# A change to a kernel

A Trainium2 kernel in raw Bass. Each change is traced through the code before it is run; then its result is given, and at the end why.

## The inputs

From the reference program:

~~~python
D_MODEL = 1024
BATCH = 1
SEQ = 4096
DEPTH = 1
CHUNK = 64
N_MIXERS = 4
HEAD_DIM = 64
W_MIX = D_MODEL
N_HEADS = W_MIX // HEAD_DIM
N_KV_HEADS = 4
KV_W = N_KV_HEADS * HEAD_DIM
SWA_WINDOW = 128
SWA_PREV_CHUNKS = SWA_WINDOW // CHUNK - 1
CHUNK_PREV = 8
REL_CLIP = 128
CONV_WIDTH = 3
N_MEM = 256
MEM_HEADS = 4
MEM_HEAD_DIM = 128
MEM_W = MEM_HEADS * MEM_HEAD_DIM
BRANCH_W = W_MIX + MEM_W
DECAY_LORA = 64
ICLR_LORA = 64
RWKV_HEADS = N_HEADS
RWKV_HEAD_DIM = HEAD_DIM
GN_EPS = 64e-5
NORM_EPS = 1e-6
NEG_INF = -1e30
P_A = 3 * W_MIX
P_B = W_MIX + 2 * KV_W
P_C = 3 * W_MIX
P_D = 3 * W_MIX + DECAY_LORA + ICLR_LORA
P_MIX = (P_A, P_B, P_C, P_D)
kernel_name = 'interleaved_chunk_causal_hybrid_trunk'
_drawn_inputs = setup_inputs
def setup_inputs(seed: int = 0) -> dict:
    key = jax.random.key(seed)
    ks = jax.random.split(key, 26)
    f32 = jnp.float32
    def nrm(k, shape, scale):
        return jax.random.normal(k, shape, f32) * scale
    n_a, n_b, n_c, n_d = _n_of(0), _n_of(1), _n_of(2), _n_of(3)
    extra = BRANCH_W + MEM_W
    return {
        'x': nrm(ks[0], (BATCH, SEQ, D_MODEL), 1.0),
        'mem': nrm(ks[1], (BATCH, N_MEM, D_MODEL), 1.0),
        'pre_norm': 1.0 + nrm(ks[2], (DEPTH, D_MODEL), 0.1),
        'post_norm': 1.0 + nrm(ks[3], (DEPTH, D_MODEL), 0.1),
        'mem_norm': 1.0 + nrm(ks[4], (DEPTH, D_MODEL), 0.1),
        'w_mem_kv': nrm(ks[5], (DEPTH, D_MODEL, 2 * MEM_W), D_MODEL ** -0.5),
        'w_out': nrm(ks[6], (DEPTH, BRANCH_W, D_MODEL), BRANCH_W ** -0.5),
        'w_in_a': nrm(ks[7], (n_a, D_MODEL, P_A + extra), D_MODEL ** -0.5),
        'conv_a': nrm(ks[8], (n_a, CONV_WIDTH, W_MIX), CONV_WIDTH ** -0.5),
        'w_in_b': nrm(ks[9], (n_b, D_MODEL, P_B + extra), D_MODEL ** -0.5),
        'sinks_b': nrm(ks[10], (n_b, N_HEADS), 1.0),
        'w_in_c': nrm(ks[11], (n_c, D_MODEL, P_C + extra), D_MODEL ** -0.5),
        'relbias_c': nrm(ks[12], (n_c, N_HEADS, 2 * REL_CLIP + 1), 0.5),
        'w_in_d': nrm(ks[13], (n_d, D_MODEL, P_D + extra), D_MODEL ** -0.5),
        'mu_d': jax.random.uniform(ks[14], (n_d, P_D), f32, 0.0, 1.0),
        'w0_d': jax.random.uniform(ks[15], (n_d, W_MIX), f32, -2.0, 4.0),
        'w2_d': nrm(ks[16], (n_d, DECAY_LORA, W_MIX), DECAY_LORA ** -0.5),
        'a0_d': nrm(ks[17], (n_d, W_MIX), 0.5),
        'a2_d': nrm(ks[18], (n_d, ICLR_LORA, W_MIX), ICLR_LORA ** -0.5),
        'kk_d': 0.85 + nrm(ks[19], (n_d, W_MIX), 0.1),
        'ka_d': 1.0 + nrm(ks[20], (n_d, W_MIX), 0.1),
        'rk_d': nrm(ks[21], (n_d, W_MIX), 0.1),
        'lnw_d': 1.0 + nrm(ks[22], (n_d, W_MIX), 0.1),
        'lnb_d': nrm(ks[23], (n_d, W_MIX), 0.02),
    }
def setup_inputs(seed=0):
    import zlib
    import numpy as np
    out = dict(_drawn_inputs(seed))
    spreads = {}
    factors = {'mem_norm': 7.083}
    for name, (base, spread) in spreads.items():
        noise = np.random.default_rng([zlib.crc32(name.encode()), seed]).standard_normal(out[name].shape)
        drawn = base * np.exp(spread * noise) if base else spread * noise
        out[name] = __import__('jax').numpy.asarray(drawn.astype(out[name].dtype))
    for name, factor in factors.items():
        out[name] = (out[name] * factor).astype(out[name].dtype)
    return out
~~~

## The kernel

This version passes the check below. Parts that the changes do not touch are left out, as marked.

~~~python
from contextlib import ExitStack
import concourse.bass as bass
from concourse import mybir
P = 128
D = 1024
SEQ = 4096
T = 512
NT = SEQ // T
SUB = T // P
KT = D // P
HK = KT // 2
CONV = 3
HALO = CONV - 1
MH = 4
HD = 128
NM = 256
# ... lines 17 to 19 left out
HALF = 512
EPS = 1e-6
SCALE = HD ** -0.5
MACROS = NT // 2
PAIRS = 20
PRODUCTS = 7
ALL_PAIRS = MACROS * PAIRS
# ... lines 27 to 36 left out
R1, R5, R6, R3, R7, R2, R4, M0 = range(PRODUCTS + 1)
# ... lines 38 to 41 left out
OUT = MACROS
OUT_PAIRS = NT * SUB // 2
LAST_PAIR = ALL_PAIRS + OUT_PAIRS - 1
OUT_STEPS = [(ALL_PAIRS + j, r) for j in range(OUT_PAIRS) for r in range(PRODUCTS)]
HB = MH // 2
BLOCK = (HK + HB) * P
# ... lines 48 to 51 left out
SUMS_MACRO = MACROS - 2
SUMS_AFTER = list(range(8, 8 + 2 * HK + 1, 2))
SUMS_AT = [PRODUCTS * i + 13 for i in SUMS_AFTER[:HK]]
# ... lines 55 to 60 stand in the diff
SCORE_AT = [34 + 79 * n // (HEADS - 1) for n in range(HEADS)]
TURN_AT = [s + 3 for s in SCORE_AT]
WEIGH_AT = [s + 4 for s in SCORE_AT]
# ... lines 64 to 66 left out
for _p, _r in ORDER:
    UNIT_OF[_p, _r] = len(UNIT_OF) + len(KV_UNIT)
    _s = (_p - (MACROS - 1) * PAIRS) * PRODUCTS + _r
    if _s in KV_AT:
        for _h in range(2):
            KV_UNIT[KV_AT.index(_s), _h] = len(UNIT_OF) + len(KV_UNIT)
# ... lines 73 to 115 left out
def seven_to(p):
    return p + 1 - DIRECT
def hop_count(m, r):
    return (R2, M0, R3, R5, R6, R7, R4).index(r) + 1 if m == 0 else m * PRODUCTS + r + 1
def trunk(nc, x, x_t, mem, mem_x, in_gains, post_g, conv, w_in, w_kv, w_conv, w_mem, out):
# ... lines 121 to 125 left out
    with ExitStack() as ctx:
        base = -(-nc.sbuf_base // 64) * 64
        KB = 1024
        def at(name, offset, shape, dt=f32):
            return nc.alloc_sbuf_tensor_at(name, [P] + list(shape), dt, offset=base + offset)
# ... lines 131 to 136 left out
        X_AT = 140 * KB
# ... lines 138 to 140 left out
        M_AT = Z_AT + 4 * (HALO + T) * 4
        mix = at("mix", M_AT, [4, T])
        U_AT = M_AT + 8 * KB
# ... lines 144 to 155 left out
        C_AT = S_AT + 4 * KB
# ... lines 157 to 166 left out
        ysq = at("ysq", C_AT + 1440, [2, 2])
# ... lines 168 to 172 left out
        y_bias = at("y_bias", C_AT + 1632, [1])
# ... lines 174 to 180 left out
        k_lo = at("k_lo", X_AT + 4 * KB, [MH, NM], f32r)
        probs = at("probs", X_AT + 8 * KB, [2, SUB, NM])
        pt_hi = at("pt_hi", X_AT + 16 * KB, [MT, T], f32r)
        pt_lo = at("pt_lo", X_AT + 20 * KB, [MT, T], f32r)
        v_hi = at("v_hi", X_AT + 24 * KB, [MT, MH * HD], f32r)
        v_lo = at("v_lo", X_AT + 28 * KB, [MT, MH * HD], f32r)
        q_hi = at("q_hi", 136 * KB, [T], f32r)
        q_lo = at("q_lo", 138 * KB, [T], f32r)
# ... lines 189 to 191 left out
        mw_split = [at("mw_split0", S_AT, [2, HALF], f32r), at("mw_split1", 136 * KB, [2, HALF], f32r)]
        out_slots = [at("out_slot0", Q_AT, [2, BLOCK], f32r), at("out_slot1", 122 * KB, [2, BLOCK], f32r),
                     at("out_slot2", 112 * KB, [2, BLOCK], f32r)]
# ... lines 195 to 203 stand in the diff
        bank_a = [psum[:, 0, :], psum[:, 1, :]]
        bank_x = psum[:, 2, :]
        bank_b = psum[:, 3, :]
        rs_kept = nc.dram_tensor("rs_kept", [NT + 1, T], f32, kind="Internal").ap()
        spread_rs = [psum[:, 4, :], psum[:, 5, :]]
        kv_out = psum[:, 5, 0:NM]
        v_out = psum[:, 6:8, :]
# ... lines 211 to 217 stand in the diff
        sums_kept = nc.dram_tensor("sums_kept", [4, P, HK, HALF], f32, kind="Internal").ap()
        mw_kept = nc.dram_tensor("mw_kept", [PRODUCTS, HB, P, 2, HALF], f32, kind="Internal").ap()
        g_kept = nc.dram_tensor("g_kept", [NT * SUB, 2, P, HK + HB, P], f32, kind="Internal").ap()
# ... lines 221 to 256 left out
        hop_lo_done = sem("hop_lo_done")
        s1_done = sem("s1_done")
        p5_done = sem("p5_done")
        u2_done = sem("u2_done")
        c12_done = sem("c12_done")
        c22_done = sem("c22_done")
# ... lines 263 to 284 left out
        mw_stream_dma = [sem(f"mw_stream_dma{n}") for n in range(HB)]
        mw_used = sem("mw_used")
        first_mixed = sem("first_mixed")
# ... lines 288 to 303 left out
        ysq_done = sem("ysq_done")
        ysd_done = sem("ysd_done")
# ... lines 306 to 311 left out
        y_gained = sem("y_gained")
        bias_done = sem("bias_done")
# ... lines 314 to 330 left out
        def raw_used(eng, p, x):
            if p < DIRECT:
                eng.wait_ge(first_unit_lo, FIRST_UNITS.index((p, x)) + 1)
# ... lines 334 to 339 left out
        def mix_free(eng, p, tile):
            if p == ALL_PAIRS:
                eng.wait_ge(g_kept_dma, 32 * 4 * MACROS)
            else:
                eng.wait_ge(y_final, 2 * (p - ALL_PAIRS) - 1 + tile)
# ... lines 345 to 358 left out
        def temp(p, r):
            return mix[:, OF[r], :] if p >= ALL_PAIRS else TEMP[r]
# ... lines 361 to 366 left out
        def temp_free(eng, p, r):
            kind = kind_of(p)
            if kind in "qcy":
                eng.wait_ge({R3: c12_done, R7: c22_done, R2: c11_done}[r], seven_to(p))
# ... lines 371 to 380 left out
        def zb_free(eng, p):
            m = p // PAIRS
            if kind_of(p) == "q":
                if row_of(p) > FIRST_Q:
                    eng.wait_ge(q_kept_dma, 16 * (2 * m + 1))
                elif m < MACROS - 1:
# ... lines 387 to 394 left out
                eng.wait_ge(q_kept_dma, 16 * count("q", p))
            else:
                eng.wait_ge(m_kept_dma, 16 * 2)
# ... lines 398 to 404 stand in the diff
            if tile == NT:
                return mem_x.rearrange("(p c) d -> p c d", c=NM // P)[:, c, :]
            return x[tile * T:(tile + 1) * T, :].rearrange("(p c) d -> p c d", c=SUB)[:, c, :]
        @block.sync
        def _(sp):
# ... lines 410 to 433 left out
            def load_stream(j, r):
                n = STREAM.index((j, r))
                for k in range(HB):
                    if n:
                        sp.wait_ge(mw_used, HB * (n - 1) + k + 1)
                    sp.dma_start(mw_stream[:, k, :, :].bitcast(f32), mw_kept[r, k]).then_inc(mw_stream_dma[k], 16)
# ... lines 440 to 472 left out
            for p, r in ORDER[:UNITS0]:
# ... lines 474 to 480 left out
                if r == R4 and p in X_AFTER:
                    sp.wait_ge(hop_lo_done, PRODUCTS)
# ... lines 483 to 503 left out
            for m in range(1, MACROS):
                for i in range(PAIRS):
                    p = m * PAIRS + i
                    for r in range(PRODUCTS):
# ... lines 508 to 523 left out
                        if now == 2:
                            sp.wait_ge(hop_lo_done, (m + 1) * PRODUCTS)
# ... lines 526 to 552 left out
                        if now == (PAIRS - 1) * PRODUCTS + R1:
                            sp.wait_ge(tap0_done, 4 * 4 * MACROS)
                            sp.wait_ge(halo_out, 2 * 4 * MACROS)
                            load_stream(0, R5)
                        if now == (PAIRS - 1) * PRODUCTS + R5:
                            sp.wait_ge(hop_lo_done, OUT * PRODUCTS + R1 + 1)
                            load_out(R6)
                        if now == (PAIRS - 1) * PRODUCTS + R6:
                            sp.wait_ge(hop_lo_done, OUT * PRODUCTS + R5 + 1)
# ... lines 562 to 566 left out
                                load_raw(ALL_PAIRS, x)
                    if i in X_AFTER and m + 1 < MACROS:
                        sp.wait_ge(hop_lo_done, (m + 1) * PRODUCTS)
# ... lines 570 to 580 stand in the diff
                if j:
                    load_stream(j, R3)
                if j + 1 < OUT_PAIRS:
                    for x in (X21, X11, X12):
                        load_raw(ALL_PAIRS + j + 1, x)
                load_stream(j, R2)
# ... lines 587 to 593 stand in the diff
            n = NT * SUB - 1
            for half in range(2):
                part = slice(half * HALF, (half + 1) * HALF)
                sp.wait_ge(y_final, n + half + 1)
                sp.dma_start(out[n * P:(n + 1) * P, part], x_res[n % XP][:, part]).then_inc(out_last, 16)
            sp.wait_ge(out_last, 32)
        @block.gpsimd
        def _(pool):
# ... lines 602 to 604 left out
            pool.memset(eps[:], EPS).then_inc(consts_set, 1)
# ... lines 606 to 610 left out
            def load_row(tile, c):
                if tile == 2 and c == 0:
                    pool.wait_ge(first_unit_lo, len(FIRST_UNITS))
                pool.wait_ge(squared, SUB * tile + c)
                pool.dma_start(row[:], rows_of(tile, c)).then_inc(row_dma, 16)
            def spread_wide(tile, n=T):
                pool.wait_ge(rs_done, tile + 1)
                pool.dma_start(rs_kept[tile, 0:n].rearrange("(p c) -> p c", p=P), tok_rs[:, tile % 2, 0:n // P]).then_inc(rs_out_dma, 16)
                pool.wait_ge(rs_out_dma, 16 * (tile - 1))
                pool.wait_ge(normed, KT * tile)
                pool.dma_start(rs_wide[:, 0:n], rs_kept[tile, 0:n].partition_broadcast(P)).then_inc(rs_wide_dma, 16)
# ... lines 622 to 636 stand in the diff
                m, i, kind = p // PAIRS, row_of(p), kind_of(p)
                if kind == "q":
                    pool.wait_ge(c12_done, seven_to(p))
                    pool.wait_ge(c22_done, seven_to(p))
                    pool.wait_ge(c11_done, seven_to(p))
                    pool.wait_ge(copied, count("qcy", p) + 1)
                    pool.dma_start(kept_as(q_kept, m, i - FIRST_Q), zb[:, :, HALO:]).then_inc(q_kept_dma, 16)
                if kind == "m":
                    pool.wait_ge(silu_done, silu_count(p, R4))
                    pool.dma_start(kept_as(m_kept, m, i), zb[:, :, HALO:] if p == 1 else mix[:]).then_inc(m_kept_dma, 16)
                if kind == "g":
                    group = (i - FIRST_C) // 4
                    pool.wait_ge(gated, 4 * (count("g", p) + 1))
                    for f in range(2):
                        pool.dma_start(g_kept[2 * SUB * m:2 * SUB * (m + 1), group // 2, :, group % 2 * 2 + f, :].rearrange("s p n -> p s n"),
                                       flat(mix[:, 2 * f:2 * f + 2, :]).rearrange("p (s n) -> p s n", n=P)).then_inc(g_kept_dma, 16)
# ... lines 653 to 657 left out
            def out_sums_in(k):
                if k:
                    pool.wait_ge(sums_kept_dma, 16 * k)
                else:
                    pool.wait_ge(mw_lo, HB * PRODUCTS)
# ... lines 663 to 667 left out
            def memory_rows_in(k):
# ... lines 669 to 672 left out
                for tile in range(2):
                    pool.dma_start(out_sums[:, 2 * tile:2 * tile + 2, :], w_mem[tile, :, k:MH:HB, :]).then_inc(mw_raw_dma, 16)
# ... lines 675 to 677 left out
            for p in range((MACROS - 1) * PAIRS):
# ... lines 679 to 681 left out
                for step in range(PRODUCTS * i, PRODUCTS * (i + 1)):
                    if m == SUMS_MACRO and step in MW_AT:
                        memory_rows_out(MW_AT.index(step))
                        if MW_AT.index(step) == PRODUCTS - 1:
# ... lines 686 to 688 left out
                if m == SUMS_MACRO and i in SUMS_AFTER:
                    k = SUMS_AFTER.index(i)
                    if k:
                        out_sums_out(k - 1)
                    if k < HK:
# ... lines 694 to 703 stand in the diff
                    if step == WEIGH_AT[n] + 1:
                        keep_gated(n)
            keep(ALL_PAIRS - 1)
            def load_residual(n):
                if n >= XP:
                    pool.wait_ge(out_dma[n % XP], 16 * (n // XP))
# ... lines 710 to 716 stand in the diff
                pool.wait_ge(y_final, n + 1)
                pool.dma_start(out[n * P:(n + 1) * P, :], x_res[n % XP][:]).then_inc(out_dma[n % XP], 16)
                if n + 2 < NT * SUB:
                    load_residual(n + 2)
            for n in range(XP):
                pool.wait_ge(out_dma[n], 16 * len(range(n, NT * SUB - 1, XP)))
        @block.scalar
        def _(act):
            def square(tile, c):
                if tile < 2:
                    src = first_rows[:, tile, c, :]
                    act.wait_ge(first_row_dma[tile][c], 16)
                else:
                    src = row[:]
                    act.wait_ge(row_dma, 16 * (SUB * (tile - 2) + c + 1))
                    act.wait_ge(sd_done, tile - 1)
                nc.scalar.activation(src, src, ACT.Square, accum_out=tok_sq[:, tile % 2, c:c + 1]).then_inc(squared, 1)
            def root(tile, n=T):
                act.wait_ge(squared, SUB * tile + n // P)
                if tile >= 2:
                    act.wait_ge(rs_done, tile - 1)
                nc.scalar.activation(tok_sd[:, tile % 2, 0:n // P], tok_sq[:, tile % 2, 0:n // P], ACT.Sqrt,
                                     scale=1.0 / D, bias=eps[:]).then_inc(sd_done, 1)
            def build_hi(u, src):
# ... lines 741 to 751 left out
                nc.scalar.activation(dst, src, ACT.Copy).then_inc(w_hi, 1)
# ... lines 753 to 770 left out
            def operand_hi(m, r):
                if m:
                    act.wait_ge(unit_done, UNIT_OF[m * PAIRS - 1, r] + 1)
                elif r in (R6, R7, R4):
                    act.wait_ge(first_done, {R6: 12, R7: 14, R4: 16}[r])
                if m == OUT:
                    act.wait_ge(stage_dma[r % 2], 16 * (r // 2 + 1))
                elif r == R1:
                    act.wait_ge(normed, normed_for(m, "11"))
                elif r == R5:
                    act.wait_ge(t_made, 4 * m + 1)
                elif r == R6:
                    act.wait_ge(t_made, 4 * m + 2)
                elif r == R3:
                    act.wait_ge(normed, normed_for(m, "22"))
                elif r == R2:
                    act.wait_ge(normed, normed_for(m, "21"))
                elif r == R7:
                    act.wait_ge(t_made, 4 * m + 3)
                elif r == R4:
                    act.wait_ge(t_made, 4 * m + 4)
                nc.scalar.activation(hop_hi[:, r, :, :], (OUT_OF if m == OUT else Y_OF)[r], ACT.Copy).then_inc(hop_hi_done, 1)
            def evacuate(p, r):
                m, kind, a = p // PAIRS, kind_of(p), bank_a[p % 2]
                if r in (R1, R5, R6):
# ... lines 796 to 804 stand in the diff
                if r == R1:
                    if DIRECT < p < ALL_PAIRS:
                        temp_free(act, p - 1, R2)
                    nc.scalar.activation(temp(p, R2), a, ACT.Copy).then_inc(s1_done, 1)
                elif r == R5:
                    if DIRECT < p < ALL_PAIRS:
                        temp_free(act, p - 1, R7)
                    nc.scalar.activation(temp(p, R7), bank_x, ACT.Copy).then_inc(p5_done, 1)
                elif r == R6:
# ... lines 814 to 823 stand in the diff
                elif r == R4 and kind == "y":
                    mix_free(act, p, 1)
                    nc.scalar.activation(mix[:, OF[r], :], a, ACT.Copy).then_inc(copied, 1)
                if kind in "mg" and r in (R3, R7, R2, R4):
# ... lines 828 to 831 left out
                    if r == R4:
                        if kind == "g" and conv_group(p):
                            act.wait_ge(gated, 4 * conv_group(p))
                        dst, src = (st[:] if kind == "g" else mix[:, OF[r], :]), a
                    else:
                        act.wait_ge({R3: c12_done, R7: c22_done, R2: c11_done}[r], seven_to(p))
# ... lines 838 to 840 left out
            def keys_values(b):
                act.wait_ge(unit_done, KV_UNIT[b, 1] + 1)
                if b < MH:
                    nc.scalar.activation(k_hi[:, b, :], kv_out, ACT.Copy).then_inc(kv_hi_done, 1)
                elif b == KV_BLOCKS - 1:
                    nc.scalar.activation(flat(v_hi[:]), flat(v_out), ACT.Copy).then_inc(kv_hi_done, 1)
            def memory_rows_hi(n):
# ... lines 848 to 857 left out
                nc.scalar.activation(mw_split[n % 2][:, 0, :], src, ACT.Copy).then_inc(mw_hi, 1)
            def query(n):
# ... lines 860 to 864 left out
                nc.scalar.activation(q_hi[:], q_raw[n % 2], ACT.Copy).then_inc(q_hi_done, 1)
            def soften(n):
# ... lines 867 to 869 left out
                for s in range(SUB):
                    nc.scalar.activation(probs[:, n % 2, s, :], scores[:, s, :], ACT.Exp, scale=SCALE, bias=nmax[:, s:s + 1],
                                         accum_out=rsum[:, s:s + 1]).then_inc(exp_done, 1)
            def turned(n):
# ... lines 874 to 876 left out
                for a in range(MT):
                    nc.scalar.activation(pt_hi[:, a, :], probs_t[:, a, :], ACT.Copy).then_inc(pt_hi_done, 1)
            def attention(step):
# ... lines 880 to 884 left out
                for n in range(HEADS):
                    if step == SCORE_AT[n] + 1:
                        if n + 1 < HEADS:
# ... lines 888 to 895 stand in the diff
                if step + 1 in KV_AT:
                    for half in range(2):
                        kv_hi(KV_AT.index(step + 1), half)
            def first_units_hi(x):
                for p in range(DIRECT):
                    raw_landed(act, p, x)
                    nc.scalar.activation(first_unit(p, x)[0], raw(p, x), ACT.Copy).then_inc(first_unit_hi, 1)
            def first_outputs(n):
                p, f, t, bank = first_output(n)
                act.wait_ge(first_done, (5 if n < 4 else 9) + n)
                dst = mix[:, 2 * f + t, :] if p == 0 else zb[:, 2 * f + t, HALO:]
# ... lines 907 to 913 left out
            for half in range(2):
                two = slice(2 * half, 2 * half + 2)
                act.wait_ge(normed, 2 * half + 2)
                nc.scalar.activation(hop_hi[:, R1, two, :], Y11[:, two, :], ACT.Copy).then_inc(first_hop_hi, 1)
# ... lines 918 to 925 left out
            nc.scalar.activation(hop_hi[:, R6, :, :], Y12, ACT.Copy).then_inc(hop_hi_done, 1)
# ... lines 927 to 932 left out
            operand_hi(0, R6)
# ... lines 934 to 937 left out
            operand_hi(0, R7)
            first_outputs(6)
            first_outputs(7)
            operand_hi(0, R4)
            for p in range(DIRECT, ALL_PAIRS):
                m, i = divmod(p, PAIRS)
                for r in range(PRODUCTS):
                    step = i * PRODUCTS + r
# ... lines 946 to 953 stand in the diff
                    if i == PAIRS - 1 and m + 1 < OUT and r in (R1, R5, R3, R7, R4):
                        operand_hi(m + 1, {R1: R1, R5: R5, R3: R6, R7: R3, R4: R7}[r])
                    if i == PAIRS - 1 and m + 1 == OUT and r in (R1, R5, R7, R2):
                        operand_hi(OUT, {R1: R1, R5: R5, R7: R6, R2: R3}[r])
                    if m == SUMS_MACRO and step in MW_AT:
                        memory_rows_hi(MW_AT.index(step))
                    if m and step == R1:
                        operand_hi(m, R2)
                    if m and step == R6:
                        operand_hi(m, R4)
# ... lines 964 to 973 stand in the diff
                p = ALL_PAIRS + n // 2
                if n == 0:
                    act.wait_ge(q_lo_done, HEADS)
                if n % 2 == 0:
                    act.wait_ge(c12_done, seven_to(p))
                    act.wait_ge(c11_done, seven_to(p))
                else:
                    act.wait_ge(copied, count("qcy", p) + 1)
                    act.wait_ge(c22_done, seven_to(p))
                if n >= 2:
# ... lines 984 to 990 stand in the diff
                                     bias=eps[:]).then_inc(ysd_done, 1)
# ... lines 992 to 1007 stand in the diff
            act.wait_ge(ysq_done, NT * SUB + 1)
            act.wait_ge(bias_done, 1)
            act.wait_ge(yrs_done, NT * SUB - 2)
            nc.scalar.activation(ysd[:, 1:2], ysq[:, 1, 1:2], ACT.Sqrt, scale=1.0 / D, bias=y_bias[:]).then_inc(ysd_done, 1)
        @block.vector
        def _(dve):
            def inverse(tile, n=T):
                dve.wait_ge(sd_done, tile + 1)
                if tile >= 4:
                    dve.wait_ge(rs_out_dma, 16 * (tile - 3))
                rs = tok_rs[:, tile % 2, :]
                nc.vector.reciprocal(rs[:, 0:n // P], tok_sd[:, tile % 2, 0:n // P]).then_inc(rs_done, 1)
                if tile >= 2:
                    return
                dve.wait_ge(rs_done, tile + 1)
                for c in range(n // P):
                    nc.vector.tensor_scalar(diag_of(tile)[:, c * P:(c + 1) * P], ident[:], rs[:, c:c + 1], None,
                                            ALU.mult).then_inc(diag_done, 1)
            def norm(tile, k):
# ... lines 1027 to 1032 left out
                nc.vector.scalar_tensor_tensor(out=y, in0=y, scalar=gains[:, 0, k:k + 1], in1=spread_rs[tile] if tile < 2 else rs_wide[:],
                                               op0=ALU.mult, op1=ALU.mult).then_inc(normed, 1)
            def token_sum(m, n):
# ... lines 1036 to 1038 left out
                elif n == 1:
                    dve.wait_ge(normed, normed_for(m, "22"))
                    dve.wait_ge(hop_lo_done, hop_count(m, R5))
# ... lines 1042 to 1045 left out
                else:
                    dve.wait_ge(hop_lo_done, hop_count(m, R2))
# ... lines 1048 to 1072 left out
            def operand_lo(m, r):
                dve.wait_ge(hop_hi_done, hop_count(m, r))
                nc.vector.tensor_tensor(hop_lo[:, r, :, :], (OUT_OF if m == OUT else Y_OF)[r], hop_hi[:, r, :, :].bitcast(f32),
                                        ALU.subtract).then_inc(hop_lo_done, 1)
# ... lines 1077 to 1149 left out
            def add(p, r):
                kind = kind_of(p)
                dve.wait_ge(unit_done, UNIT_OF[p, r] + 1)
                if r == R3:
                    dve.wait_ge(u2_done, seven_to(p))
                    src, done = bank_x, c12_done
                elif r == R7:
                    dve.wait_ge(p5_done, seven_to(p))
                    src, done = bank_a[p % 2], c22_done
                else:
                    dve.wait_ge(s1_done, seven_to(p))
                    src, done = bank_b, c11_done
                dst = temp(p, r)
                if kind in "qc":
                    if r == R3:
                        zb_free(dve, p)
# ... lines 1166 to 1172 stand in the diff
                kind, n, group = kind_of(p), OF[r], conv_group(p)
                if r != R4:
                    src = temp(p, r)
                elif kind == "g":
                    src = st[:]
                else:
                    dve.wait_ge(unit_done, UNIT_OF[p, R4] + 1)
                    src = bank_a[p % 2]
                if kind == "g":
                    dve.wait_ge(silu_done, 4 * count("mg", p) + ORDER_OF[r])
                    dve.wait_ge(b_used, 4 * group + ORDER_OF[r])
                elif r != R4:
                    dve.wait_ge({R3: c12_done, R7: c22_done, R2: c11_done}[r], seven_to(p))
                if kind == "u":
                    dst, done = zb[:, n, HALO:], z_done
                    if r == R4:
                        dve.wait_ge(copied, count("qcy", p))
                else:
                    dst, done = mix[:, n, :], (b_used if kind == "b" else gated)
                    if kind == "b":
                        dve.wait_ge(tap0_done, 4 * group + n + 1)
                nc.vector.tensor_tensor(dst, src, dst, ALU.mult).then_inc(done, 1)
            def convolve(p, n):
# ... lines 1196 to 1206 left out
                nc.vector.tensor_scalar(z[:, 0:HALO], halo, 1.0, None, ALU.mult).then_inc(halo_in, 1)
                if n % 2:
                    dve.wait_ge(halo_in, k)
                    nc.vector.tensor_scalar(z_halo[:, j, :], z[:, T:T + HALO], 1.0, None, ALU.mult).then_inc(halo_out, 1)
# ... lines 1211 to 1217 left out
                nc.vector.tensor_scalar(dst, z[:, 2:2 + T], w[:, 2:3], None, ALU.mult).then_inc(tap2_done, 1)
                dve.wait_ge(tap2_done, k + 1)
                nc.vector.scalar_tensor_tensor(out=dst, in0=z[:, 1:1 + T], scalar=w[:, 1:2], in1=dst,
                                               op0=ALU.mult, op1=ALU.add).then_inc(tap1_done, 1)
                dve.wait_ge(tap1_done, k + 1)
                dve.wait_ge(halo_in, k + 1)
                nc.vector.scalar_tensor_tensor(out=dst, in0=z[:, 0:T], scalar=w[:, 0:1], in1=dst,
                                               op0=ALU.mult, op1=ALU.add).then_inc(tap0_done, 1)
# ... lines 1226 to 1228 left out
            def row_maxima(n):
# ... lines 1230 to 1234 left out
                nc.vector.tensor_scalar(nmax[:], rmax[:], -SCALE, None, ALU.mult).then_inc(nmax_done, 1)
            def soften(n):
# ... lines 1237 to 1239 left out
                for s in range(SUB):
                    row = probs[:, n % 2, s, :]
                    nc.vector.tensor_scalar(row, row, rinv[:, s:s + 1], None, ALU.mult).then_inc(probs_done, 1)
# ... lines 1243 to 1247 left out
            def gate(n):
# ... lines 1249 to 1252 left out
                nc.vector.tensor_tensor(gated_mem[:, n % 2, :], mem_o, m_raw[n % 2], ALU.mult).then_inc(mem_gated, 1)
# ... lines 1254 to 1269 left out
            def memory(p, r, step):
                if 13 <= step < 15:
                    dve.wait_ge(rs_wide_dma, 16 * (NT - 1))
                    dve.wait_ge(mem_dma, 16)
                    for k in range(HK * (step - 13), HK * (step - 13) + HK):
                        y = mem_in[:, k, :]
                        nc.vector.scalar_tensor_tensor(out=y, in0=y, scalar=gains[:, 1, k:k + 1], in1=rs_wide[:, 0:NM],
                                                       op0=ALU.mult, op1=ALU.mult).then_inc(normed, 1)
# ... lines 1278 to 1286 left out
            def first_units_lo(x):
                for p in range(DIRECT):
                    hi, lo = first_unit(p, x)
                    dve.wait_ge(first_unit_hi, FIRST_UNITS.index((p, x)) + 1)
# ... lines 1291 to 1315 left out
            nc.vector.tensor_tensor(hop_lo[:, R6, :, :], Y12, hop_hi[:, R6, :, :].bitcast(f32),
                                    ALU.subtract).then_inc(hop_lo_done, 1)
# ... lines 1318 to 1324 left out
            operand_lo(0, R6)
# ... lines 1326 to 1328 left out
            operand_lo(0, R7)
            operand_lo(0, R4)
            for p in range(DIRECT, ALL_PAIRS):
                m, i = divmod(p, PAIRS)
                kind = kind_of(p)
                for r in range(PRODUCTS):
                    step = i * PRODUCTS + r
# ... lines 1336 to 1343 stand in the diff
                    if r == R1 and p and kind_of(p - 1) == "g":
                        use(p - 1, R4)
                    if kind in "ub":
                        if r in (R3, R7, R2, R4):
# ... lines 1348 to 1353 stand in the diff
                        convolve(p, r - R1 + 1)
                    ahead(m, step)
                    if m == SUMS_MACRO:
                        for k, first in enumerate(SUMS_AT):
                            if first <= step < first + 4:
                                out_sum(k, step - first)
                        if step - 1 in MW_AT:
# ... lines 1361 to 1368 stand in the diff
                        if r in (R6, R7):
                            token_sum(m + 1, {R6: 1, R7: 2}[r])
                    if m and step == R1:
                        operand_lo(m, R7)
                    if m and step == R5:
                        operand_lo(m, R2)
                        token_sum(m, 3)
                    if m and step == R3:
                        operand_lo(m, R4)
                    if m + 1 < MACROS:
                        for half, (squares, roots, norms) in enumerate(prefetch_steps(m)):
# ... lines 1380 to 1385 stand in the diff
                            token_sum(m + 1, 0)
                    if m + 1 == MACROS:
                        memory(p, r, step)
            def finish(n):
                one = slice(n % 2, n % 2 + 1)
                y, row = flat(mix[:, n % 2 * 2:n % 2 * 2 + 2, :]), x_res[n % XP][:]
                dve.wait_ge(ysd_done, n + 1)
# ... lines 1393 to 1396 left out
                nc.vector.scalar_tensor_tensor(out=y, in0=y, scalar=yrs[:, one], in1=post_gain[:],
                                               op0=ALU.mult, op1=ALU.mult).then_inc(y_scaled, 1)
                dve.wait_ge(x_res_dma[n % XP], 16 * (n // XP + 1))
                dve.wait_ge(y_scaled, n + 1)
# ... lines 1401 to 1424 stand in the diff
            nc.vector.reciprocal(yrs[:, 1:2], ysd[:, 1:2]).then_inc(yrs_done, 1)
            dve.wait_ge(yrs_done, n + 1)
            dve.wait_ge(x_res_dma[n % XP], 16 * (n // XP + 1))
            for half in range(2):
                part = row[:, half * HALF:(half + 1) * HALF]
                dve.wait_ge(y_gained, 2)
                nc.vector.scalar_tensor_tensor(out=part, in0=mix[:, 2 + half, :], scalar=yrs[:, 1:2], in1=part,
                                               op0=ALU.mult, op1=ALU.add).then_inc(y_final, 1)
        @block.tensor
        def _(pe):
            def product(dst, left, right, first, last):
                (a, b), (c, d) = left, right
                nc.tensor.matmul(dst, a, c, start=first, stop=False, skip_group_check=True)
# ... lines 1438 to 1462 left out
            def memory_rows(p, r, k):
                if r in STREAMED:
                    pe.wait_ge(mw_stream_dma[k], 16 * (STREAM.index((p - ALL_PAIRS, r)) + 1))
# ... lines 1466 to 1471 left out
            def multiply(p, r):
# ... lines 1473 to 1478 left out
                if i == 0 or p == DIRECT and r != R1:
                    pe.wait_ge(hop_lo_done, hop_count(m, r))
                if r == R1:
                    bank_read(p - 2)
                elif r == R5 and p > DIRECT:
                    pe.wait_ge(c12_done, seven_to(p - 1))
                elif r == R6:
                    pe.wait_ge(s1_done, seven_to(p))
                elif r == R3:
                    pe.wait_ge(p5_done, seven_to(p))
                elif r == R7:
                    pe.wait_ge(u2_done, seven_to(p))
                elif r == R2 and p > DIRECT:
                    pe.wait_ge(c11_done, seven_to(p - 1))
                elif r == R4:
                    pe.wait_ge(c22_done, seven_to(p))
# ... lines 1495 to 1550 left out
            def multiply_first(n):
# ... lines 1552 to 1556 left out
                if n and n % 4 == 0:
                    pe.wait_ge(hop_lo_done, n // 4)
# ... lines 1559 to 1598 left out
def kernel(**inputs):
# ... lines 1600 to 1608 left out
    def pair(col):
        first, second = columns(w_in, col), columns(w_in, col + P)
# ... lines 1611 to 1638 left out
~~~

## The check

Each version is built for the chip and then run in the instruction-level simulator with its race detector on. The run must end, and the outputs must be finite and agree with the reference within bounds. A version can fail by a data race, a semaphore race, a deadlock, NaN or inf, wrong values, a read of memory that it has not written, or a refusal by the build. The simulator fills memory that was never written with NaN and refuses most reads of bytes that still belong to an earlier tile.

## Change 1, to the kernel above

~~~diff
--- before.py
+++ after.py
@@ -55,6 +55,7 @@
 MW_ORDER = [R1, R3, R2, R5, R6, R7, R4]
 MW_AT = [15 + 3 * n + 3 * (n // PRODUCTS) for n in range(HB * PRODUCTS)]
 OUT_RAW_AT = 127
+MEM_SQUARES = (108, 118)
 KV_BLOCKS = 2 * MH
 KV_AT = [18 + 2 * b for b in range(KV_BLOCKS)]
 HEADS = NT * MH
@@ -195,9 +196,9 @@
         post_gain = at("post_gain", 118 * KB, [D])
         out_raws = at("out_raws", 128 * KB, [4, BLOCK])
         mw_kept_rows = {R1: at("mw_r1", X_AT + 16 * KB, [HB, 2, HALF], f32r), R6: at("mw_r6", X_AT + 24 * KB, [HB, 2, HALF], f32r),
-                        R7: at("mw_r7", U_AT, [HB, 2, HALF], f32r), R4: at("mw_r4", X_AT, [HB, 2, HALF], f32r)}
+                        R7: at("mw_r7", U_AT, [HB, 2, HALF], f32r), R4: at("mw_r4", X_AT + 8 * KB, [HB, 2, HALF], f32r)}
         mw_stream = at("mw_stream", Z_AT, [HB, 2, HALF], f32r)
-        x_res = [at(f"x_res{n}", X_AT + (8 + 4 * n) * KB, [D]) for n in range(2)]
+        x_res = [at(f"x_res{n}", X_AT + 4 * n * KB, [D]) for n in range(2)]
         XP = len(x_res)
         junk = at("junk", S_AT, [2, HALF])
         psum = ctx.enter_context(nc.psum_tensor("banks", [P, 8, HALF], f32))
@@ -211,7 +212,7 @@
         scores = psum[:, 4:6, :].rearrange("p a (b m) -> p (a b) m", b=2)
         probs_t = psum[:, 6:8, :]
         mem_o = psum[:, 6, :]
-        first_temp = {R1: psum[:, 4, :], R5: psum[:, 5, :]}
+        first_temp = {R1: psum[:, 4, :], R5: psum[:, 5, :], R6: psum[:, 6, :]}
         w_split = nc.dram_tensor("w_split", [STEPS, P, UNIT], f32, kind="Internal").ap()
         q_kept = nc.dram_tensor("q_kept", [MACROS, MH, 2, P, T], f32, kind="Internal").ap()
         m_kept = nc.dram_tensor("m_kept", [MACROS, MH, 2, P, T], f32, kind="Internal").ap()
@@ -398,7 +399,7 @@
         def normed_for(m, block):
             return 2 * KT * m + ("11", "21", "12", "22").index(block) * HK + HK
         def prefetch_steps(m):
-            return (41, 52, 63), (69, 80, 91)
+            return ((20, 27, 34, 41), 43, 63), ((54, 60, 66, 72), 74, 91)
         def rows_of(tile, c):
             if tile < 2:
                 return x[tile * T + c * P:tile * T + (c + 1) * P, :]
@@ -570,11 +571,11 @@
                         load_x(X_AFTER[i], m + 1)
             sp.wait_ge(hop_lo_done, OUT * PRODUCTS + R6 + 1)
             load_out(R7)
+            load_stream(0, R3)
             sp.wait_ge(hop_lo_done, OUT * PRODUCTS + R3 + 1)
             load_out(R2)
             sp.wait_ge(gated, 4 * 4 * MACROS)
             load_rows(R7)
-            load_stream(0, R3)
             sp.wait_ge(hop_lo_done, OUT * PRODUCTS + R7 + 1)
             load_out(R4)
             for j in range(OUT_PAIRS):
@@ -587,7 +588,7 @@
                 if j + 1 < OUT_PAIRS:
                     load_raw(ALL_PAIRS + j + 1, X22)
                 if j == 0:
-                    sp.wait_ge(hop_lo_done, OUT * PRODUCTS + R4 + 1)
+                    sp.wait_ge(hop_lo_done, OUT * PRODUCTS + R2 + 1)
                     load_rows(R4)
                 if j + 1 < OUT_PAIRS:
                     load_stream(j + 1, R5)
@@ -622,15 +623,18 @@
             def rows(m, step):
                 for half, (squares, roots, norms) in enumerate(prefetch_steps(m)):
                     tile = 2 * (m + 1) + half
-                    if step == squares - 11:
+                    if step == squares[0] - 6:
                         load_row(tile, 0)
                     for c in range(1, SUB):
-                        if step == squares + 3 * c - 2:
+                        if step == squares[c - 1] + 1:
                             load_row(tile, c)
                     if step == roots + 2:
                         spread_wide(tile)
-                if m == MACROS - 2 and step == 100:
-                    load_row(NT, 0)
+                if m == MACROS - 2:
+                    if step in (MEM_SQUARES[0] - 6, MEM_SQUARES[0] + 1):
+                        load_row(NT, int(step > MEM_SQUARES[0]))
+                    if step == MEM_SQUARES[1] + 3:
+                        spread_wide(NT, NM)
             def kept_as(kept, m, f):
                 return kept[m, 2 * f:2 * f + 2].rearrange("f t p n -> p (f t) n")
             def keep(p):
@@ -694,10 +698,6 @@
                         out_sums_in(k)
             for step in range(PAIRS * PRODUCTS):
                 p, r = divmod(step, PRODUCTS)
-                if step == 2:
-                    load_row(NT, 1)
-                if step == 7:
-                    spread_wide(NT, NM)
                 if r == R5 and p:
                     keep((MACROS - 1) * PAIRS + p - 1)
                 for n in range(HEADS):
@@ -710,7 +710,7 @@
                 pool.dma_start(x_res[n % XP][:], x[n * P:(n + 1) * P, :]).then_inc(x_res_dma[n % XP], 16)
             pool.wait_ge(unit_done, FIRST_OUT)
             pool.dma_start(post_gain[:], post_g).then_inc(post_dma, 16)
-            pool.wait_ge(hop_lo_done, OUT * PRODUCTS + R2 + 1)
+            pool.wait_ge(hop_lo_done, (OUT + 1) * PRODUCTS)
             load_residual(0)
             load_residual(1)
             for n in range(NT * SUB - 1):
@@ -796,9 +796,16 @@
                     act.wait_ge(unit_done, UNIT_OF[p, r] + 1)
                 if r == R4:
                     act.wait_ge(unit_done, UNIT_OF[p, R4] + 1)
-                if p == ALL_PAIRS and r in (R1, R5):
+                if p == ALL_PAIRS and r in (R1, R5, R6):
                     act.wait_ge(mem_gated, HEADS)
-                    nc.scalar.activation(first_temp[r], a if r == R1 else bank_x, ACT.Copy).then_inc(s1_done if r == R1 else p5_done, 1)
+                    done = {R1: s1_done, R5: p5_done, R6: u2_done}[r]
+                    nc.scalar.activation(first_temp[r], bank_x if r == R5 else a, ACT.Copy).then_inc(done, 1)
+                    return
+                if p == ALL_PAIRS and r == R3:
+                    mix_free(act, p, 1)
+                    for first, later, done in ((R6, R3, u2_done), (R5, R7, p5_done), (R1, R2, s1_done)):
+                        act.wait_ge(done, seven_to(p))
+                        nc.scalar.activation(temp(p, later), first_temp[first], ACT.Copy).then_inc(first_mixed, 1)
                     return
                 if p >= ALL_PAIRS and r in (R1, R5, R6):
                     mix_free(act, p, int(r == R5))
@@ -814,10 +821,6 @@
                     if DIRECT < p < ALL_PAIRS:
                         temp_free(act, p - 1, R3)
                     nc.scalar.activation(temp(p, R3), a, ACT.Copy).then_inc(u2_done, 1)
-                    if p == ALL_PAIRS:
-                        for first, later in ((R5, R7), (R1, R2)):
-                            act.wait_ge(s1_done if first == R1 else p5_done, seven_to(p))
-                            nc.scalar.activation(temp(p, later), first_temp[first], ACT.Copy).then_inc(first_mixed, 1)
                 elif r == R4 and kind in "qc":
                     zb_free(act, p)
                     nc.scalar.activation(zb[:, 2, HALO:], a, ACT.Copy).then_inc(copied, 1)
@@ -888,8 +891,6 @@
                             query(n + 1)
                         soften(n)
             def memory(p, r, step):
-                if step in (1, 4):
-                    square(NT, step // 4)
                 if step == 15:
                     act.wait_ge(normed, NT * KT + KT)
                     nc.scalar.activation(mem_hi[:], mem_in[:], ACT.Copy).then_inc(mem_hi_done, 1)
@@ -946,8 +947,6 @@
                     if m + 1 == MACROS:
                         if step - 1 in KV_AT:
                             keys_values(KV_AT.index(step - 1))
-                        if step == 5:
-                            root(NT, NM)
                         attention(step)
                     evacuate(p, r)
                     ahead(m, step)
@@ -964,10 +963,15 @@
                     if m + 1 < MACROS:
                         for half, (squares, roots, norms) in enumerate(prefetch_steps(m)):
                             tile = 2 * (m + 1) + half
-                            if step in range(squares, squares + 3 * SUB, 3):
-                                square(tile, (step - squares) // 3)
+                            if step in squares:
+                                square(tile, squares.index(step))
                             if step == roots:
                                 root(tile)
+                        if m == MACROS - 2:
+                            if step in MEM_SQUARES:
+                                square(NT, MEM_SQUARES.index(step))
+                            if step == MEM_SQUARES[1] + 1:
+                                root(NT, NM)
                     else:
                         memory(p, r, step)
             def norm_root(n):
@@ -984,7 +988,7 @@
                     act.wait_ge(ysd_done, n - 1)
                 nc.scalar.activation(flat(junk), flat(mix[:, n % 2 * 2:n % 2 * 2 + 2, :]), ACT.Square,
                                      accum_out=ysq[:, n % 2, 0:1]).then_inc(ysq_done, 1)
-                act.wait_ge(ysq_done, n + 1)
+                act.wait_ge(ysq_done, n + 1 + (n == NT * SUB - 2))
                 if n >= 2:
                     act.wait_ge(yrs_done, n - 1)
                 nc.scalar.activation(ysd[:, n % 2:n % 2 + 1], ysq[:, n % 2, 0:1], ACT.Sqrt, scale=1.0 / D,
@@ -992,16 +996,17 @@
             for n, (p, r) in enumerate(OUT_STEPS):
                 if r == R1 and p > ALL_PAIRS:
                     norm_root(2 * (p - ALL_PAIRS) - 1)
-                if r in (R1, R5, R6) or r == R4 and p < LAST_PAIR:
+                if r in (R1, R5, R6) or r == R4 and p < LAST_PAIR or n == R3:
                     evacuate(p, r)
                 ahead(OUT, n)
+                if (p, r) == (LAST_PAIR, R2):
+                    act.wait_ge(c22_done, seven_to(p))
+                    act.wait_ge(ysd_done, NT * SUB - 2)
+                    nc.scalar.activation(junk[:, 0, :], mix[:, 3, :], ACT.Square, accum_out=ysq[:, 1, 0:1]).then_inc(ysq_done, 1)
                 if r == R2:
                     norm_root(2 * (p - ALL_PAIRS))
-                if n < 3:
-                    operand_hi(OUT, (R7, R2, R4)[n])
-            act.wait_ge(c22_done, seven_to(LAST_PAIR))
-            act.wait_ge(ysd_done, NT * SUB - 2)
-            nc.scalar.activation(junk[:, 0, :], mix[:, 3, :], ACT.Square, accum_out=ysq[:, 1, 0:1]).then_inc(ysq_done, 1)
+                if n in (0, 2, 3):
+                    operand_hi(OUT, {0: R7, 2: R2, 3: R4}[n])
             act.wait_ge(unit_done, ALL_UNITS)
             nc.scalar.activation(junk[:, 1, :], bank_a[LAST_PAIR % 2], ACT.Square,
                                  accum_out=ysq[:, 1, 1:2]).then_inc(ysq_done, 1)
@@ -1166,7 +1171,7 @@
                     dst = zb[:, OF[r], HALO:]
                 if kind == "y":
                     if p == ALL_PAIRS:
-                        dve.wait_ge(first_mixed, 2)
+                        dve.wait_ge(first_mixed, (R3, R7, R2).index(r) + 1)
                     dst = mix[:, OF[r], :]
                 nc.vector.tensor_tensor(dst, src, temp(p, r), ALU.add).then_inc(done, 1)
             def use(p, r):
@@ -1336,8 +1341,6 @@
                     if m + 1 == MACROS:
                         if step - 1 in KV_AT:
                             keys_values(KV_AT.index(step - 1))
-                        if step == 6:
-                            inverse(NT, NM)
                         attention(step)
                     if r in (R3, R7, R2):
                         add(p, r)
@@ -1348,6 +1351,8 @@
                             use(p, r)
                     if kind == "g" and r in (R7, R2, R4):
                         use(p, {R7: R3, R2: R7, R4: R2}[r])
+                    if p == ALL_PAIRS - 1 and r == R4:
+                        use(p, R4)
                     if kind == "u" and r == R4:
                         convolve(p, 0)
                     if kind == "b" and r in (R1, R5, R6):
@@ -1361,8 +1366,8 @@
                             memory_rows_lo(MW_AT.index(step - 1))
                         if step + 1 in MW_AT and MW_AT.index(step + 1) % PRODUCTS >= 3:
                             memory_rows_sum(MW_AT.index(step + 1))
-                    if i == PAIRS - 1 and m + 1 == OUT and r in (R5, R6, R7, R2):
-                        operand_lo(OUT, {R5: R1, R6: R5, R7: R6, R2: R3}[r])
+                    if i == PAIRS - 1 and m + 1 == OUT and r in (R5, R6, R2):
+                        operand_lo(OUT, {R5: R1, R6: R5, R2: R6}[r])
                     if i == PAIRS - 1 and m + 1 < OUT:
                         if r in (R5, R6, R7, R2):
                             operand_lo(m + 1, {R5: R1, R6: R5, R7: R6, R2: R3}[r])
@@ -1380,6 +1385,8 @@
                             tile = 2 * (m + 1) + half
                             if step == roots + 1:
                                 inverse(tile)
+                        if m == MACROS - 2 and step == MEM_SQUARES[1] + 2:
+                            inverse(NT, NM)
                             if 0 <= step - norms < KT:
                                 norm(tile, step - norms)
                         if step == 99:
@@ -1401,24 +1408,21 @@
                 nc.vector.tensor_tensor(row, y, row, ALU.add).then_inc(y_final, 1)
             for n, (p, r) in enumerate(OUT_STEPS):
                 j = p - ALL_PAIRS
-                if n == 0:
-                    use(ALL_PAIRS - 1, R4)
                 if r == R4 and p < LAST_PAIR:
                     finish(2 * j)
                 if r in (R3, R7, R2):
                     add(p, r)
                 if (p, r) == (LAST_PAIR, R2):
+                    dve.wait_ge(ysq_done, NT * SUB - 1)
+                    nc.vector.tensor_scalar(y_bias[:], ysq[:, 1, 0:1], 1.0 / D, EPS, ALU.mult, ALU.add).then_inc(bias_done, 1)
+                    nc.vector.tensor_tensor(mix[:, 3, :], mix[:, 3, :], post_gain[:, HALF:], ALU.mult).then_inc(y_gained, 1)
                     finish(2 * j)
                 ahead(OUT, n)
                 if r == R1 and j:
                     finish(2 * j - 1)
-                if n in (0, 1, 3):
-                    operand_lo(OUT, {0: R7, 1: R2, 3: R4}[n])
+                if n in (0, 1, 3, 4):
+                    operand_lo(OUT, {0: R3, 1: R7, 3: R2, 4: R4}[n])
             n, row = NT * SUB - 1, x_res[(NT * SUB - 1) % XP]
-            dve.wait_ge(c22_done, seven_to(LAST_PAIR))
-            dve.wait_ge(ysq_done, n + 1)
-            nc.vector.tensor_scalar(y_bias[:], ysq[:, 1, 0:1], 1.0 / D, EPS, ALU.mult, ALU.add).then_inc(bias_done, 1)
-            nc.vector.tensor_tensor(mix[:, 3, :], mix[:, 3, :], post_gain[:, HALF:], ALU.mult).then_inc(y_gained, 1)
             dve.wait_ge(ysq_done, n + 2)
             nc.vector.tensor_tensor(mix[:, 2, :], bank_a[LAST_PAIR % 2], post_gain[:, 0:HALF], ALU.mult).then_inc(y_gained, 1)
             dve.wait_ge(ysd_done, n + 1)
~~~

### Trace

1. Hunks in order.
- `MEM_SQUARES = (108, 118)` is new.
- `mw_kept_rows[R4]` moves to X_AT + 8 KB, and `x_res` moves to X_AT + 0 and + 4 KB.
- `first_temp` gains R6, in PSUM bank 6.
- `prefetch_steps` now returns tuples of square steps, roots 43 and 74, norms 63 and 91.
- Sync: `load_stream(0, R3)` is issued earlier, and `load_rows(R4)` waits for R2's low half instead of R4's.
- Pool `rows`: new row steps; memory row 1 and `spread_wide(NT, NM)` move into macro MACROS - 2. The old calls in the last macro go. The residual wait becomes `(OUT + 1) * PRODUCTS`.
- Scalar: `evacuate` at ALL_PAIRS handles R6 and a new R3 case (`u2_done`, `first_mixed`). Memory squares and root move. The last square of `mix[:, 3, :]` moves before `norm_root`. `operand_hi(OUT, ...)` is now at n = 0, 2, 3.
- Vector: `first_mixed` counts 1, 2, 3; `use(ALL_PAIRS - 1, R4)` moves into the pair loop; the `operand_lo` schedule changes; `inverse(NT, NM)` is inserted in the prefetch block; y_bias and y_gained move.

2. Memory row squares. With MACROS = 4, MACROS - 2 is 2. Pool at m = 2 issues `load_row(8, 0)` at step 102 and `load_row(8, 1)` at step 109; the scalar engine squares at 108 and 118, root at 119, vector `inverse(NT, NM)` at 120, `spread_wide(NT, NM)` at 121. Waits: `load_row(8, 0)` needs squared >= 32 and `load_row(8, 1)` needs 33. Tiles 0 to 7 supply 32 and the square at step 108 supplies the 33rd. The counts agree.

3. Row loads for tiles. `squares[0] - 6` is 14 for half 0; rows 1 to 3 load at `squares[c - 1] + 1`, which is 21, 28, 35, with squares at 20, 27, 34, 41. For half 1: loads at 48, 55, 61, 67, squares at 54, 60, 66, 72. One square precedes each later load, so this chain closes on `squared` and `row_dma`.

4. Roots. Half 0: `root` at 43, `inverse` at 44, `spread_wide` at 45. Half 1: 74, 75, 76. `spread_wide` waits `normed >= KT * tile` before overwriting `rs_wide`, so for tile 2 it needs 16 and for tile 3 it needs 24. Question: who brings normed from 16 to 24?

5. The vector prefetch block after the diff reads, by indentation:
`for half, (squares, roots, norms) in enumerate(prefetch_steps(m)):` at 24 columns, with `tile = ...` and `if step == roots + 1: inverse(tile)` at 28 columns. Then `if m == MACROS - 2 and step == MEM_SQUARES[1] + 2:` stands at 24 columns, which ends the for body. `inverse(NT, NM)` is at 28, and the untouched `if 0 <= step - norms < KT:` is also at 28. That makes the norm test part of the new `if` body, no longer of the loop. Python accepts this, since `norms` and `tile` keep the loop's last values.

6. Running it by hand. At m = 0, step 63: the for loop tests steps 44 and 75 only; the new `if` is false as m is not 2. `norm(2, 0)` is not called. Step 70: the same. Step 91, half 1: the same. At m = 2, step 120: the `if` is true, norms is 91, step - norms is 29, and 29 < 8 is false. So `norm` is called for no tile from 2 to 7. Before the change steps 63 to 70 and 91 to 98 each called it, giving 16 increments per macro.

7. Other sources of `normed`. The prologue norms tiles 0 and 1 and gives 16, as the count `normed_for(0, "22")` = 16 requires. The other printed increment is in vector `memory`, reached only at m + 1 == MACROS, steps 13 and 14. Nothing printed supplies increments between them during macro 0. Part of the vector code is left out, but the removed calls are exactly those that the counts `2 * KT * m` are built on.

8. Consequence. Pool at m = 0, step 76, runs `spread_wide(3)` and waits `normed >= 24`, while the semaphore stands at 16: the pool queue stops there. The scalar engine in the last pair of macro 0 at r = R1 runs `operand_hi(1, R1)`, which waits `normed >= normed_for(1, "11")` = 16 + 4 = 20, also never reached. With hop_hi_done stuck, `operand_lo(1, R1)` on the vector engine waits, and the tensor engine's `pe.wait_ge(hop_lo_done, hop_count(1, r))` for i == 0 cannot pass. The vector engine cannot get to `memory`, macro 3, which would be the only later increment. All queues end waiting.

9. Could something fail earlier? The new `first_temp[R6]`, the moved `x_res` and the R4 rows are used in the out phase, and the `use(ALL_PAIRS - 1, R4)` move is in macro 3; none of it is reached. Before the stall the changed work is the row loads, squares and roots of tiles 2 and 3. The tok slots are tile % 2, and `root` waits `rs_done >= tile - 1`. The row buffer is guarded by `squared`. For tile 2, `rs_wide` is written once and never overwritten, since `spread_wide(3)` stalls before its DMA into it. The skipped norms remove accesses and so add no conflict there.

10. Remaining places, briefly. `first_temp[R6]` is bank 6, shared with `mem_o`; the scalar engine waits `mem_gated >= HEADS` first, which closes the last read of mem_o. The `first_mixed` order R3, R7, R2 matches the counts 1, 2, 3, and s1, p5 and u2 are each incremented once for p = ALL_PAIRS, the R3 branch using `seven_to(p)`. At LAST_PAIR the scalar square of `mix[:, 3, :]` supplies the 31st ysq count, and `norm_root(30)` adds the 32nd; the wait there was raised by one to 32. The vector wait for NT * SUB - 1 = 31 matches. The x_res writes now wait for all low halves of OUT, 35. The R4 rows wait only for R2's low half, but X_AT use by other operands rests on lines left out. None of these runs before the stall.

11. Build side: the code is legal Python, no new operand breaks a rule of engine or memory, and PSUM is touched by the scalar and vector engines only. Weighing: the missing `norm` calls are certain on every schedule and met in macro 0, ahead of any doubt in the out phase. The forecast is that the run stops with pool waiting for normed 24 and the scalar engine for 20.

Verdict before the run: it deadlocks (chance of passing: 2 in 100).

### Result

The version deadlocked.

~~~text
DeadlockException: Deadlock detected!
simulate(): machine quiescent with 7 timeline(s) still parked — deadlock:
  Core 0: DVE waits for an instruction of its own.
  Core 0: DVE is stuck at I-6499 (TensorTensor, kernel.py:1054): normed (Sem161) is 16 and must be >= 28. DVE I-7966 (TensorScalarPtr, kernel.py:1281) would add 1, but comes 895 instructions after this wait, on the same engine; 7 more instructions would add to it.
  Core 0: ACT is stuck at I-3250 (EventSemaphore, just before kernel.py:752): w_sum (Sem136) is 52 and must be >= 53. DVE I-6510 (TensorTensor, kernel.py:1120) would add 1, but comes 6 instructions after I-6499, where DVE is stuck; 91 more instructions would add to it.
  Core 0: SP is stuck at I-436 (DMACopy, kernel.py:453): w_lo (Sem138) is 90 and must be >= 91. DVE I-6501 (TensorTensor, kernel.py:1125) would add 1, but comes 1 instruction after I-6499, where DVE is stuck; 177 more instructions would add to it.
  Core 0: PL is stuck at I-2221 (DMACopy, kernel.py:622): normed (Sem161) is 16 and must be >= 24. DVE I-7966 (TensorScalarPtr, kernel.py:1281) would add 1, but comes 895 instructions after I-6499, where DVE is stuck; 7 more instructions would add to it.
  Core 0: PE is stuck at I-11504 (EventSemaphore, just before kernel.py:1441): w_lo (Sem138) is 90 and must be >= 91. DVE I-6501 (TensorTensor, kernel.py:1125) would add 1, but comes 1 instruction after I-6499, where DVE is stuck; 177 more instructions would add to it.
~~~

## Trying a fix

Step 5 found it: the inserted `if` captures the norm test. The message confirms step 8's pool wait: normed 16, wanted 24. DVE parks at 28, matching `normed_for(1, "12")` = 16 + 12, likely in `token_sum(1, 0)`. Tiles 2 to 7 need their norms restored; moving the `if` below suffices.

~~~diff
--- before.py
+++ after.py
@@ -1386,8 +1386,8 @@
                             if step == roots + 1:
                                 inverse(tile)
+                            if 0 <= step - norms < KT:
+                                norm(tile, step - norms)
                         if m == MACROS - 2 and step == MEM_SQUARES[1] + 2:
                             inverse(NT, NM)
-                            if 0 <= step - norms < KT:
-                                norm(tile, step - norms)
                         if step == 99:
                             token_sum(m + 1, 0)
~~~

Each half again makes eight increments, at steps 63 to 70 and 91 to 98: `normed` reaches 24 before pool's step 76 and 32 before step 99. By step 121 of macro 2 it is 64, as `spread_wide(NT, NM)` requires. The risk is what the deadlock hid: the shifted rows at X_AT, the new `first_temp`, and the reordered last squares, whose counts of 31, 32 and 33 agree. Left-out lines keep some doubt. Chance of passing: 82 in 100.

The patched version failed with a data race.

~~~text
RaceCondition: Single-core race (core 0)
WRITE(junk_111) without proper synchronization with prior op WRITE(junk_111) which is Activation instruction #1082, but this WRITE is only synchronized with Activation instructions through #1081.
Prior Instruction I-5712 : ACT Activation wait:S[ysd_done]>=30 out=[dt.float32@junk_111_set:[[1024, 128], [1, 512]], dt.float32@ysq_76_set+2:[[4, 128], [1, 1]]] in=[dt.float32@mix_55_set+1536:[[2048, 128], [1, 512]], 0, 1, 0] func=ActivationFunctionType.Square  update:S[ysq_done]++1
Current Instruction I-5716 : ACT Activation wait:S[ysd_done]>=29 out=[dt.float32@junk_111_set:[[1024, 128], [1, 1024]], dt.float32@ysq_76_set:[[4, 128], [1, 1]]] in=[dt.float32@mix_55_set:[[2048, 128], [1, 1024]], 0, 1, 0] func=ActivationFunctionType.Square  update:S[ysq_done]++1
~~~

### A second try, on top of the first

The first fault is gone: the run reaches the output tail, where a race that the deadlock hid now shows. I-5712 is the moved square of `mix[:, 3, :]`, waiting `ysd_done` >= 30 and writing `junk[:, 0, :]`. I-5716 is the square in `norm_root(30)`, waiting `ysd_done` >= 29 and writing all 1024 elements of `junk`. The change put the first before the second; the next printed wait on `ysq_done`, for 32, follows I-5716, so nothing orders the two writes. Before the change, the `ysq_done` wait inside `norm_root(30)` stood between them. One repair is to make the scalar engine wait for I-5712: `norm_root(0)` to `norm_root(29)` give 30 counts, I-5712 the 31st. A wait for 31 directly after it touches no other pair.

~~~diff
--- before.py
+++ after.py
@@ -1004,4 +1004,5 @@
                     act.wait_ge(ysd_done, NT * SUB - 2)
                     nc.scalar.activation(junk[:, 0, :], mix[:, 3, :], ACT.Square, accum_out=ysq[:, 1, 0:1]).then_inc(ysq_done, 1)
+                    act.wait_ge(ysq_done, NT * SUB - 1)
                 if r == R2:
                     norm_root(2 * (p - ALL_PAIRS))
~~~

The wait counts only earlier scalar squares, so it cannot deadlock, and it orders the two writes of `junk`. The 32nd increment now also follows the 31st explicitly. The later write to `junk[:, 1, :]` already follows the wait for 32. What remains is the short tail: the vector engine's update of `mix[:, 3, :]` relies on `c22_done` only through the scalar square, and the outputs are not yet compared. Chance of passing: 87 in 100.

The patched version passed the check.

The pass confirms both edits together: the norm test is back in the loop, and the wait for 31 orders the two writes of `junk`. The patched version was not run on a chip. The patch cures the deadlock and keeps the change's new schedule. The scalar engine now starts the square in `norm_root(30)` only after the early square of `mix[:, 3, :]` has completed. The hunks of the out phase passed only together.

## Why change 1 failed

The rule comes from the code: a wait needs increments that can be reached. Before the change, the norm test stood inside the loop over both halves, and each of macros 0 to 2 gave 16. The Trainium skill's page "Debugging Trainium Hangs" names unsatisfiable semaphore waits as a usual cause of a hang, so a chip would hang too.

The second fault was in the change as well and was hidden by the deadlock. The rule, as the race message applies it: two writes of the same bytes by the scalar engine need between them an explicit drain or a wait that can pass only once the first has completed. Program order and a wait on another semaphore at an older count do not give it. No printed line reads `junk`, so this race alone is not shown to give wrong values on a chip.

The trace in hindsight. The forecast was right, and steps 5 to 7 decided it: the norm test left the loop, and normed stays 16 with 24 asked by Pool.

Step 8 is partly false: "With hop_hi_done stuck, `operand_lo(1, R1)` on the vector engine waits". The vector engine stops earlier, at a wait for normed 28. Its account of the scalar engine, "waits `normed >= normed_for(1, "11")` = 16 + 4 = 20", is not where that queue stops: the message has it at w_sum 52 of 53. The tensor engine does not stop at the `hop_lo_done` wait either: the message has it at w_lo 90 of 91. Step 11 repeats the error: "the scalar engine for 20" should be w_sum 53. Its "PSUM is touched by the scalar and vector engines only" holds only for the lines that the change touches, since the tensor engine's matmuls write PSUM as well.

The result settles the doubt of step 7 about left-out vector code: no other increment arrives in time.

Step 10 counts the `ysq_done` increments rightly, 31 and then 32, but looks only at the counts. It misses that both squares write `junk`, and that no wait between them shows the first to be complete.

To carry over. When a statement is inserted inside a nested loop body, check by indentation which block the untouched lines below it now belong to, and recount the semaphore increments that those lines gave against the waits that need them. When an instruction moves ahead of another on the same engine, check also which wait used to separate their accesses to the same bytes, scratch outputs included.
